# A change to a kernel

A Trainium2 kernel in raw Bass. Each change is traced through the code before it is run; then its result is given, and at the end why.

## The inputs

From the reference program:

~~~python
D_MODEL = 1024
BATCH = 1
SEQ = 1024
DEPTH = 2
GRID_W = 64
CTX_LEN = 256
D_MIX = 1024
HEAD_DIM = 64
EPS = 1e-6
A_GROUPS = 4
A_WIDTH = A_GROUPS * HEAD_DIM
CHUNK = 128
B_HEADS = 8
B_KV_HEADS = 2
B_GROUP = B_HEADS // B_KV_HEADS
B_WIDTH = B_HEADS * HEAD_DIM
B_KV_WIDTH = B_KV_HEADS * HEAD_DIM
Q_BLOCK = 128
ATTN_SCALE = HEAD_DIM ** -0.5
ROPE_THETA = 10000.0
HALF_ROT = HEAD_DIM // 2
ROPE_FREQS = HALF_ROT // 2
C_HEADS = 4
C_WIDTH = C_HEADS * HEAD_DIM
M_CHUNK = 128
F_BIAS_LO = 3.0
F_BIAS_HI = 6.0
SPLIT_SIZES = (A_WIDTH, A_WIDTH, A_WIDTH,
               B_WIDTH, B_KV_WIDTH, B_KV_WIDTH, B_WIDTH,
               C_WIDTH, C_WIDTH, C_WIDTH, C_WIDTH, C_WIDTH, 4 * C_HEADS)
D_IN = 3 * A_WIDTH + 2 * B_WIDTH + 2 * B_KV_WIDTH + 5 * C_WIDTH + 4 * C_HEADS
DEPTH_2 = 1
GLA_HEADS = 4
GLA_DK = 128
GLA_DV = 256
GLA_RANK = 16
GLA_TAU = 16.0
GLA_CHUNK = 64
GLA_QK = GLA_HEADS * GLA_DK
GLA_V = GLA_HEADS * GLA_DV
RET_HEADS = 4
RET_DK = 128
RET_DV = 256
def setup_inputs(seed=0):
    out = dict(first_inputs(seed))
    for name, value in second_inputs(seed + 1).items():
        if name != "x":
            out[name + "_2"] = value
    return out
def setup_inputs(seed=0):
    import zlib
    import numpy as np
    out = dict(_drawn_inputs(seed))
    spreads = {}
    factors = {'b_s': 8.0,
     'g_q': 8.0,
     'g_k': 8.0,
     'g_head': 5.52,
     'b_router_group_2': 3.547,
     'b_router_expert_2': 3.763}
    for name, (base, spread) in spreads.items():
        noise = np.random.default_rng([zlib.crc32(name.encode()), seed]).standard_normal(out[name].shape)
        drawn = base * np.exp(spread * noise) if base else spread * noise
        out[name] = __import__('jax').numpy.asarray(drawn.astype(out[name].dtype))
    for name, factor in factors.items():
        out[name] = (out[name] * factor).astype(out[name].dtype)
    return out
~~~

## The kernel

This version passes the check below. Parts that the changes do not touch are left out, as marked.

~~~python
from contextlib import ExitStack
import numpy as np
import concourse.bass as bass
from concourse import mybir
F32 = mybir.dt.float32
I32 = mybir.dt.int32
U32 = mybir.dt.uint32
ALU = mybir.AluOpType
ACT = mybir.ActivationFunctionType
AX = mybir.AxisListType.X
NC_T = 2
NL_T = 8
NT = NC_T + NL_T
T = NT * 128
ARENA = 53200
# ... lines 16 to 25 left out
    def by(self, *key):
        self.n += self.step
        assert self.at.setdefault(key, self.n) == self.n, key
        return self.sem, self.step
    def of(self, *key):
        return self.sem, (self.at[key] if self.counted else self.at.get(key, 1))
# ... lines 32 to 38 left out
    def seq(self, e, ins):
        self.n += 1
        ins.then_inc(self.sem, 1)
        e.wait_ge(self.sem, self.n)
# ... lines 43 to 51 left out
def bc(ap, n):
    return ap.unsqueeze(len(ap.shape)).broadcast_to(list(ap.shape) + [n])
# ... lines 54 to 56 left out
def mm(e, out, pairs):
    n = len(pairs)
    for i, (l, r) in enumerate(pairs):
        ins = e.matmul(out, l, r, start=(i == 0), stop=(i == n - 1))
    return ins
def turn(e, pairs, idn):
    for o, i in pairs:
        ins = e.transpose(o, i, idn)
    return ins
def tile(t):
    return slice(t * 128, (t + 1) * 128)
def half(g):
    return slice(g * 512, (g + 1) * 512)
class Arena:
    def __init__(self, arena):
        self.arena, self.at = arena, 0
# ... lines 73 to 87 left out
    before = None
# ... lines 89 to 92 left out
        before = u
    next(before, None)
    next(before, None)
def program(nc, I, out):
    with ExitStack() as ctx:
        arena = ctx.enter_context(nc.sbuf_tensor("arena", [128, ARENA], F32))
        psum = ctx.enter_context(nc.psum_tensor("psum", [128, 8, 512], F32))
# ... lines 100 to 116 left out
        P = [psum[:, i, :] for i in range(8)]
# ... lines 118 to 123 left out
        vo, ao, go = own("vector_step"), own("scalar_step"), own("gpsimd_step")
# ... lines 125 to 134 left out
        ident, ones, sel4, bsel, small = al(128), al(128), al(4, 128), al(128), al(64)
# ... lines 136 to 139 left out
        MODs, MOD2 = [al(24, 2), al(24, 2)], al(48, 2)
# ... lines 141 to 165 left out
        def w_ready(name):
            return w_in_[wat[name]].of(name)
        proj, turned, prod = signal("pe_projected"), signal("pe_turned"), signal("pe_multiplied")
        acop, aexp, arst = signal("a_copied"), signal("a_exponentials"), signal("a_rstd")
        vsta, vcop, vmul = signal("v_statistics"), signal("v_copied"), signal("v_products")
        gmul = signal("g_products")
        cv_in = landed("conditions_landed")
        const_in, stage_in = landed("constants_landed"), landed("stage_constants_landed")
        qk_in = landed("rotation_and_gains_landed")
        rows_in = [landed(f"rows_landed{t}") for t in range(NT)]
# ... lines 176 to 220 left out
        def a_inv_root(e, s_, n):
            ao.seq(e, e.activation(s_, s_, ACT.Ln, bias=eps, scale=1.0 / n))
            return e.activation(s_, s_, ACT.Exp, scale=-0.5)
# ... lines 224 to 309 left out
        def a_norm_out(e, l, t, b):
# ... lines 311 to 313 left out
            for j in range(4):
                ins = e.activation(xT[:, j, tile(t)], b[:, tile(j)], ACT.Identity,
                                   bias=mod_of(l)[:, j, v:v + 1], scale=AM[:, j, v:v + 1])
# ... lines 317 to 871 left out
        def a_att(e, l):
            units = att_units(l)
            for u in range(len(units) + 2):
# ... lines 875 to 879 left out
                if u < len(units):
                    n, st = att_tiles(l, u) * 128, sts[:, u % 6, :]
                    if u > 1:
                        e.wait_ge(*turned.of("P", l, u - 2, att_tiles(l, u - 2) // 2 - 1))
                    for r in (1, 0):
                        e.wait_ge(*vsta.of("att", l, u, r))
                        e.activation(Pm[:, u % 2, r * n:(r + 1) * n], att_scores(l, u, r), ACT.Exp, bias=st[:, 2 + r:3 + r],
                                     scale=0.125, accum_out=st[:, 4 + r:5 + r]).then_inc(*aexp.by("att", l, u, r))
# ... lines 888 to 1024 left out
        def a_ml(e, l):
# ... lines 1026 to 1041 left out
            for p, t in enumerate(ML4):
# ... lines 1043 to 1047 left out
                if p == 0:
# ... lines 1049 to 1051 left out
                    e.activation(B, B, ACT.Ln, bias=1.0).then_inc(*aexp.by("soft", l))
# ... lines 1053 to 1079 left out
        def v_gate_rows(e, l):
            e.wait_ge(*acop.of("mlif", l, NT - 1))
            e.wait_ge(*stage_in.of("gates", l))
# ... lines 1083 to 1128 left out
        def pe_gate_cols(e, l):
# ... lines 1130 to 1134 left out
            turn(e, [(cols_bank(c), stack[:, tile(c)]) for c in range(NT)], ident).then_inc(*turned.by("cols", l))
# ... lines 1136 to 1157 left out
        def g_ones(e, l, t):
            e.wait_ge(*proj.of("ml4", l, t))
            e.memset(xs[:, 0:4, 128 * t + 64:128 * t + 65], 1.0).then_inc(*gmul.by("ones", l, t))
# ... lines 1161 to 1171 left out
        def pe_inc(e, l, q):
# ... lines 1173 to 1177 left out
            e.wait_ge(*gmul.of("ones", l, c))
# ... lines 1179 to 1206 left out
        def g_arg(e, l, n):
            for d in range(2):
                a3 = NMb[:, d, :].rearrange("p (h t) -> p h t", h=4)
                e.wait_ge(*stage_in.of("gates", l))
# ... lines 1211 to 1245 left out
        def pe_heads(e, l, n):
            c = tiles_of(l)[n]
            e.wait_ge(*acop.of("mlv", l, c))
            e.wait_ge(*gmul.of("ones", l, ML4[-1]))
# ... lines 1250 to 1270 left out
        def v_heads(e, l, n):
            c, s_ = tiles_of(l)[n], scst[:, n % 2, 0:8]
# ... lines 1273 to 1286 left out
        def v_head_norm(e, l, n):
            e.wait_ge(*gmul.of("sq", l, n))
            e.tensor_reduce(scst[:, n % 2, 8:12], sqb.rearrange("p (h n) -> p h n", h=4), AX, ALU.add
                            ).then_inc(*vsta.by("hn", l, n))
        def a_head_norm(e, l, n):
            e.wait_ge(*vsta.of("hn", l, n))
            a_inv_root(e, scst[:, n % 2, 8:12], 64).then_inc(*arst.by("hn", l, n))
        def g_heads(e, l, n):
# ... lines 1295 to 1297 left out
            if n:
                e.wait_ge(*vsta.of("hn", l, n - 1))
            e.tensor_tensor(sqb, h_, h_, ALU.mult).then_inc(*gmul.by("sq", l, n))
            e.wait_ge(*arst.of("hn", l, n))
# ... lines 1302 to 1306 left out
        def sp_residual(e, l, n):
# ... lines 1308 to 1314 left out
            e.dma_start(xr[:, n % 2, :], rows(l, t)).then_inc(*rows_in[2 + n % 2].by("res", l, t))
# ... lines 1316 to 1343 left out
        def v_gate_diag(e, l, n):
# ... lines 1345 to 1348 left out
            for q in range(2):
# ... lines 1350 to 1352 left out
                e.tensor_tensor(dg[:, q], mid(ident, 4), bc(cols, 128), ALU.mult).then_inc(*vsta.by("gate_row", l, n, q))
        def a_gate_rows(e, l, n):
            for q in range(2):
                e.wait_ge(*prod.of("gate_row", l, n, q))
                e.activation(gtr[:, gates_of(l)[n], half(q)], P[2 + q], ACT.Copy).then_inc(*acop.by("gate_row", l, n, q))
# ... lines 1358 to 1374 left out
        def pe_out(e, l):
# ... lines 1376 to 1379 left out
            def product(n, g, ks):
                if ks[0] == 0:
                    if n == 0:
                        e.wait_ge(*w_ready(("out", l, g)))
# ... lines 1384 to 1434 left out
            turn(e, [(P[4][:, tile(j)], Y[:, ts[0], tile(j)]) for j in range(4)], ident).then_inc(*turned.by("yab", l, 0))
            e.wait_ge(*acop.of("gate_row", l, len(gates_of(l)) - 1, 0))
            turn(e, [(P[2][:, tile(j)], Y[:, ts[0], tile(4 + j)]) for j in range(2)], ident).then_inc(*turned.by("yab", l, 1))
# ... lines 1438 to 1453 left out
            turn(e, [(P[5][:, tile(2 + j)], Y[:, ts[0], tile(6 + j)]) for j in range(2)], ident).then_inc(*turned.by("yc", l))
# ... lines 1455 to 1483 left out
        def a_out(e, l):
# ... lines 1485 to 1491 left out
            def stats(key, t, src, s_):
                if summed:
                    e.wait_ge(*arst.of(*summed[-1]))
                summed.append((key + "s", l, t))
                e.activation(sqo, src, ACT.Square, accum_out=s_).then_inc(*arst.by(key + "s", l, t))
            def root(key, t, s_):
                e.wait_ge(*arst.of(key + "s", l, t))
                a_inv_root(e, s_, 1024).then_inc(*arst.by(key, l, t))
# ... lines 1500 to 1509 left out
            for n in range(N + 1):
# ... lines 1511 to 1516 left out
                if l == DEPTH - 1 and n in (1, 2):
                    e.wait_ge(*rows_in[n - 1].of("ctx2"))
# ... lines 1519 to 1535 left out
        def v_out(e, l):
# ... lines 1537 to 1542 left out
            def gated(n, g):
# ... lines 1544 to 1548 left out
                e.tensor_tensor(xo[:, i, half(g)], P[g], gtr[:, v, half(g)], ALU.mult).then_inc(*vmul.by("outg", l, t, g))
                e.wait_ge(*rows_in[2 + n % 2].of("res", l, t))
# ... lines 1551 to 1569 left out
            def ctx_scale(u):
                e.wait_ge(*arst.of("nin", l, u))
                e.tensor_scalar(Y[:, u, :], Y[:, u, :], sso[:, 1, u:u + 1], None, ALU.mult).then_inc(*vmul.by("norm", l + 1, u))
            for n in range(N + 1):
# ... lines 1574 to 1587 left out
                if n < N:
                    t = ts[n]
                    i, sA, sB = t % 2, sso[:, 0, t:t + 1], sso[:, 1, t:t + 1]
                    if l == DEPTH - 1:
                        e.wait_ge(*arst.of("out", l, t))
                        e.wait_ge(*stage_in.of("g_final", l))
# ... lines 1594 to 1596 left out
                    e.wait_ge(*arst.of("nin", l, t))
# ... lines 1598 to 1614 left out
        mask_at = al.at - 1024
        lmask, AF = al(8, 128), al(8)
        work = al.at
        OT, Yc = al(8, 1024), al(8, 1024)
# ... lines 1619 to 1655 left out
        def due(g, slots, after=0):
            return [(h, i) for h in range(4) for i, s in enumerate(slots) if SLOTS * h + s + after == g]
        def due_next(g, slots, after=0):
# ... lines 1659 to 1675 left out
        def sp_gla_const(e):
            sp_gg_weights(e, 0)
            e.wait_ge(*turned.of("norm", 2, 0, 1))
            e.dma_start(lmask, I["k_lmask"]).then_inc(*stage_in.by("lmask"))
            for t in tiles_of(1):
                e.wait_ge(*stored[t % 2].of(1, t))
        def sp_gla(e):
# ... lines 1683 to 1701 left out
            e.dma_start(OT[:, 0:6, :], OTD).then_inc(*ot_in.by("gla"))
# ... lines 1703 to 1741 left out
        def a_gla_soft(e, h, i):
# ... lines 1743 to 1752 left out
            else:
                e.activation(E, E, ACT.Ln, bias=1.0).then_inc(*aexp.by("soft", h, d))
# ... lines 1755 to 1783 left out
        def pe_gla_tile(e, h, f, q):
            t, w = back_order()[f], weight(("gla", h), 512)
            c0 = 0 if t >= NC_T else 128
            if q == 0:
                if f == 0:
                    e.wait_ge(*w_ready(("gla", h)))
# ... lines 1790 to 1799 left out
        def pe_gla_bgm(e, t, q):
            w = weight(("bgm", 0), 512)
            if q == 0:
                if t < 2:
                    e.wait_ge(*w_ready(("bgm", 0)))
# ... lines 1805 to 1829 left out
        def pe_gla_turn(e, h, f):
            t, b = back_order()[f], tile_bank(f)
            e.wait_ge(*acop.of("gla", h, f))
            turn(e, [(b[:, tile(1)], tmb[:, f % 2, 128:256])] +
                 ([(b[:, tile(0)], tmb[:, f % 2, 0:128])] if t >= NC_T else []), ident).then_inc(*turned.by("gla", h, f))
# ... lines 1835 to 1849 left out
        def pe_gla_kdb(e, h, n):
# ... lines 1851 to 1854 left out
            turn(e, [(P[5][:, 0:128], E[:, tile(c)])], ident).then_inc(*turned.by("kdb", h, n))
# ... lines 1856 to 1884 left out
        def pe_gla_kdf(e, h, c):
# ... lines 1886 to 1892 left out
            turn(e, [(P[4][:, 0:128], KF[:, c % 2, :])], ident).then_inc(*turned.by("kdf", h, c))
# ... lines 1894 to 1973 left out
        def v_gla_scores(e, h, s):
            hf, n = s // 8, s % 8 - 1
            ac3 = gla_half(h, hf)[4]
            if n < 0:
                e.wait_ge(*prod.of("diagonal", h, hf))
                if not (h or hf):
                    e.wait_ge(*stage_in.of("lmask"))
# ... lines 1981 to 1997 left out
        def pe_gla_gg(e, h, i):
            c, part, wg = NC_T + i // 2, i % 2, weight(("gg", h), 256)
            if i == 0:
                e.wait_ge(*w_ready(("gg", h)))
# ... lines 2002 to 2032 left out
        def g_gla_gate(e, h, c):
            if not h and c == NC_T:
                e.wait_ge(*stage_in.of("gnr"))
# ... lines 2036 to 2051 left out
        def a_gla_square(e, h, c):
# ... lines 2053 to 2058 left out
            e.activation(tm[:, c % 2, :], P[3][:, 0:256], ACT.Square, accum_out=s1).then_inc(*arst.by("gla_ss", h, c))
        def a_gla_root(e, h, c):
            s1 = gst[:, c % 2:c % 2 + 1]
            e.wait_ge(*arst.of("gla_ss", h, c))
            a_inv_root(e, s1, 256).then_inc(*arst.by("gla_o", h, c))
        def v_gla_out(e, h, c):
            e.wait_ge(*arst.of("gla_o", h, c))
# ... lines 2066 to 2068 left out
        def pe_gla_out_turn(e, h, c):
# ... lines 2070 to 2073 left out
            turn(e, [(P[4][:, tile(j)], tm[:, c % 2, tile(j)]) for j in range(2)], ident).then_inc(*turned.by("gla_o", h, c))
# ... lines 2075 to 2211 left out
        def merge_free(e, name, n):
            if n >= ring[name]:
                e.wait_ge(*vmul.of("merge", name, n - ring[name]))
        def merge_m(e, name, g, t):
            n, wm = 8 * g + t, weight((name + "m", g), 512)
            if t == 0:
                e.wait_ge(*w_ready((name + "m", g)))
# ... lines 2219 to 2221 left out
        def merge_b(e, name, g, t):
            n, wb = 8 * g + t, weight((name, g), 512)
            if t == 0:
                e.wait_ge(*w_ready((name, g)))
# ... lines 2226 to 2251 left out
        def pe_y2_turn(e, t):
            e.wait_ge(*gmul.of("merge", "br", 8 + t))
            for h in range(2):
                if t:
                    e.wait_ge(*(vcop if h else acop).of("y2", t - 1))
                else:
                    e.wait_ge(*acop.of("gate_row2"))
                turn(e, [(P[7 if h else 3][:, tile(j)], Yc[:, t, tile(4 * h + j)]) for j in range(4)], ident
                     ).then_inc(*turned.by("y2", t, h))
        def a_y2(e, t):
            e.wait_ge(*turned.of("y2", t, 0))
            e.activation(OT[:, 0:4, tile(t)], P[3].rearrange("p (j t) -> p j t", j=4), ACT.Copy).then_inc(*acop.by("y2", t))
        def v_y2(e, t):
            e.wait_ge(*turned.of("y2", t, 1))
            e.tensor_copy(OT[:, 4:8, tile(t)], P[7].rearrange("p (j t) -> p j t", j=4)).then_inc(*vcop.by("y2", t))
        def merge_z(name, n):
            return raw_z[n] if name == "bg" and n < 6 else P[4 + n % ring[name]]
        def a_merge(e, name):
            for n in range(16):
# ... lines 2271 to 2280 left out
                if n >= 2:
                    e.wait_ge(*(vmul if name == "bg" else gmul).of("merge", name, n - 2))
                a_log1p(e, sg2[:, t % 2, :], merge_z(name, n)).then_inc(*aexp.by("merge", name, n))
                e.wait_ge(*vsta.of("merge", name, n))
# ... lines 2285 to 2287 left out
        def v_merge(e, name):
            for n in range(16):
# ... lines 2290 to 2298 left out
                e.wait_ge(*aexp.of("merge", name, n))
                v_logsig(e, s, merge_z(name, n), s).then_inc(*vsta.by("merge", name, n))
# ... lines 2301 to 2304 left out
                e.tensor_tensor(Yc[:, t, half(g)] if name == "bg" else s, P[n % ring[name]], s, ALU.mult
                                ).then_inc(*vmul.by("merge", name, n))
        def g_merge(e, name):
            for n in range(16):
                g, t = n // 8, n % 8
                if name == "br":
                    y_ = Yc[:, t, half(g)]
                    e.wait_ge(*vmul.of("merge", name, n))
                    e.tensor_tensor(y_, y_, sg2[:, t % 2, :], ALU.add).then_inc(*gmul.by("merge", name, n))
# ... lines 2314 to 2322 left out
        def sp_ret(e, h):
# ... lines 2324 to 2328 left out
            if h == 0:
                all_met(e, ("merged", "bg"))
                e.dma_start(rkd, I["k_rkd"]).then_inc(*stage_in.by("rkd"))
# ... lines 2332 to 2334 left out
            e.dma_start(rdm, I["k_rdm"][:, h, :]).then_inc(*stage_in.by("rdm", h))
            e.dma_start(rqd, I["k_rqd"][:, :, h, :]).then_inc(*stage_in.by("ret", h))
# ... lines 2337 to 2342 left out
        def pe_ret_in(e, h):
            w, order = weight(("ret", h), 512), back_order()
            e.wait_ge(*w_ready(("ret", h)))
# ... lines 2346 to 2371 left out
        def a_ret_in(e, h):
            order = back_order()
            for p in range(NT + 1):
                if p < NT:
# ... lines 2376 to 2382 left out
                    ins = e.activation(tmr[:, i, 128:256], P[i][:, 128:256], ACT.Copy, scale=float(128 ** -0.5))
# ... lines 2384 to 2419 left out
        def g_ret_in(e, h):
            order = back_order()
            e.wait_ge(*stage_in.of("ret", 0))
# ... lines 2423 to 2443 left out
        def pe_ret_back(e, h, n):
# ... lines 2445 to 2450 left out
            elif h:
# ... lines 2452 to 2472 left out
        def pe_ret_scores(e, h, c):
# ... lines 2474 to 2476 left out
            elif c >= NC_T + 2:
# ... lines 2478 to 2480 left out
        def pe_ret_gate(e, h, c):
            wg = weight(("rg", h), 256)
            if c == NC_T:
                e.wait_ge(*w_ready(("rg", h)))
            if c > NC_T or h:
                e.wait_ge(*(acop.of("ret_gz", h, c - 1) if c > NC_T else acop.of("ret_gz", h - 1, NT - 1)))
            mm(e, P[5][:, 0:256], [(xnT_2[:, k, tile(c)], wg[:, k, :]) for k in range(8)]).then_inc(*proj.by("rg", h, c))
        def pe_ret_turn(e, h, c):
# ... lines 2489 to 2492 left out
            turn(e, [(P[6 + i][:, tile(j)], tmr[:, i, tile(j)]) for j in range(2)], ident).then_inc(*turned.by("ret_o", h, c))
# ... lines 2494 to 2522 left out
        def v_ret_out(e, h):
            e.wait_ge(*stage_in.of("ret", h))
            v_ret_scores(e, h, NC_T)
            for c in range(NC_T, NT):
# ... lines 2527 to 2540 left out
                e.wait_ge(*arst.of("ret_o", h, c))
                e.wait_ge(*vmul.of("ret_gate", h, c))
                e.scalar_tensor_tensor(o_, o_, s2, g_, ALU.mult, ALU.mult).then_inc(*vmul.by("ret_o", h, c))
        def a_ret_turn(e, h, c):
            e.wait_ge(*turned.of("ret_o", h, c))
            e.activation(OT[:, 2 * h:2 * h + 2, tile(c - NC_T)], P[6 + c % 2][:, 0:256].rearrange("p (j t) -> p j t", j=2),
                         ACT.Copy).then_inc(*acop.by("ret_oT", h, c))
        def a_ret_out(e, h):
            for c in range(NC_T, NT):
# ... lines 2550 to 2554 left out
                elif h:
# ... lines 2556 to 2563 left out
                e.activation(o_, P[2 + i][:, 0:256], ACT.Copy, accum_out=s1).then_inc(*acop.by("ret_o", h, c))
# ... lines 2565 to 2567 left out
                if c > NC_T:
                    e.wait_ge(*arst.of("ret_ss", h, c - 1))
                e.activation(ty, o_, ACT.Square, accum_out=s2).then_inc(*arst.by("ret_ss", h, c))
                e.wait_ge(*arst.of("ret_ss", h, c))
                a_inv_root(e, s2, 256).then_inc(*arst.by("ret_o", h, c))
        def g_ret_out(e, h):
            e.wait_ge(*stage_in.of("ret", h))
# ... lines 2575 to 2579 left out
                    e.wait_ge(*prod.of("ret_o", h, c - 2))
                e.tensor_tensor(QFr[:, i, :].rearrange("p (d t) -> p d t", d=2), mid(qTr[:, ts], 2), rqd, ALU.mult
                                ).then_inc(*gmul.by("ret_q", h, c))
        def pe_ret(e):
            for h in range(4):
                pe_ret_in(e, h)
                pe_ret_out(e, h)
            e.wait_ge(*vsta.of("ret_forth", 3, NT - 2))
            merge_m(e, "br", 0, 0)
            e.wait_ge(*acop.of("ret_gz", 3, NT - 1))
            merge_m(e, "br", 0, 1)
            pe_ret_turn(e, 3, NT - 1)
        def v_ret(e):
            for h in range(4):
                v_ret_in(e, h)
                v_ret_out(e, h)
        def a_ret(e):
            for h in range(4):
                a_ret_in(e, h)
                a_ret_out(e, h)
            a_ret_turn(e, 3, NT - 1)
        def g_ret(e):
            for h in range(4):
                g_ret_in(e, h)
                g_ret_out(e, h)
        al.at = ret_work
        al.at = ret_work + 1024
        xr2, sq2, ss2 = al(2, 1024), al(1024), al(NL_T)
        gtr2 = arena[:, ret_work + 8192 + 2048:ret_work + 8192 + 3072]
        XO = xnT_2.rearrange("p k t -> p (k t)")[:, 0:8192].rearrange("p (t n) -> p t n", t=8)
        gtr3 = xnT_2.rearrange("p k t -> p (k t)")[:, 8192:9216]
        def sp_out2(e):
            load_w(e, ("out2", 0), I["w_out2"][0], 512, proj.of("merge_m", "br", 0, 7))
            load_w(e, ("out2", 1), I["w_out2"][1], 512, proj.of("merge_b", "br", 1, 7))
            e.wait_ge(*acop.of("gate_row2"))
            for t in range(NL_T):
                if t == 2:
                    sp_route(e)
                if t >= 2:
                    e.wait_ge(*vmul.of("out2x", t - 2, 1))
                e.dma_start(xr2[:, t % 2, :], X2[tile(t), :]).then_inc(*rows_in[t % 2].by("res2", t))
            for t in range(NL_T):
# ... lines 2622 to 2674 stand in the diff
            e.wait_ge(*acop.of("logits", u))
            if u:
                e.wait_ge(*vmul.of("logits", u - 1))
# ... lines 2678 to 2702 stand in the diff
                e.wait_ge(*turned.of("logits", u - 1))
            else:
                e.wait_ge(*gmul.of("lgT"))
            for r in (0, 64):
                ins = e.activation(lgT[r:r + 36, :], P[6][r:r + 36, 0:128], ACT.Copy)
            ins.then_inc(*acop.by("logits", u))
        def v_out2(e):
# ... lines 2710 to 2746 stand in the diff
                vo.seq(e, ins)
            def pick_first(oh, val, vmax, m, r_, t_):
                step(e.tensor_tensor(oh, val, bc(vmax, m), ALU.is_equal))
                step(e.tensor_tensor(oh, oh, mid(r_, n), ALU.mult))
                step(e.tensor_reduce(t_, oh, AX, ALU.max))
                step(e.tensor_tensor(oh, oh, bc(t_, m), ALU.is_equal))
            ts = slice(a, b)
            gl, el, g_, x_ = LG[:, ts, 0:4], LG[:, ts, 4:36], go_[:, ts], gx[:, ts]
            m1, m2, oh1, oh2, s_ = em[:, ts], em2[:, ts], OH[:, 0, ts], OH[:, 1, ts], s8[:, :, ts]
            e.wait_ge(*vmul.of("logits", b - 1))
            step(e.tensor_reduce(s_[:, 0], gl, AX, ALU.max))
            pick_first(g_, gl, s_[:, 0], 4, rev[:, 0:4], s_[:, 1])
            e.tensor_tensor(x_, gl, bc(s_[:, 0], 4), ALU.subtract).then_inc(*vsta.by("gx", a))
            step(e.tensor_scalar(g_, g_, -1.0, 1e30, ALU.add, ALU.mult))
            step(e.tensor_copy(m2, el))
            step(e.tensor_tensor(m1.rearrange("p t (g x) -> p (t g) x", g=4), m2.rearrange("p t (g x) -> p (t g) x", g=4),
                                 bc(g_.rearrange("p t g -> p (t g)"), 8), ALU.add))
            step(e.tensor_reduce(s_[:, 4], m1, AX, ALU.max))
            pick_first(oh1, m1, s_[:, 4], 32, rev[:, 4:36], s_[:, 5])
            step(e.scalar_tensor_tensor(m2, oh1, -3e30, m1, ALU.mult, ALU.add))
            step(e.tensor_reduce(s_[:, 6], m2, AX, ALU.max))
            pick_first(oh2, m2, s_[:, 6], 32, rev[:, 4:36], s_[:, 7])
            step(e.tensor_tensor(MS[:, ts], oh1, oh2, ALU.add))
            if a == 0:
                step(e.memset(PS[:, 0, :], 0.0))
            for t in range(a, b):
                ins = e.tensor_tensor(PS[:, t + 1, :], PS[:, t, :], MS[:, t, :], ALU.add)
                if t < b - 1:
                    step(ins)
            ins.then_inc(*vsta.by("chosen", a))
            e.wait_ge(*vsta.of("chosen", a))
        al.at = ret_work
        R, C, nx, fr, Xi, Fi, xst, rq, xe, vx, wf, zero, FX = al(8, 32), *[al(32) for _ in range(12)]
        pj, bs, gs, tmp, cb, cx = al(10, 16), al(2, 36), al(3, 32), al(16, 32), al(16, 15), al(32, 14)
        slT, cmp = al(128), al(32, 32)
        assert al.at <= ret_work + 4096
        al.at = ret_work + 4104
        wr, br, rev, tri, iota, tokid, tk, thr = al(8, 36), al(36), al(36), al(128), al(128), al(8), al(2, 8), al(16)
        rb, dl, LG, go_, gx, PS = al(2, 36), al(2, 36), al(8, 36), al(8, 4), al(8, 4), al(9, 32)
        foldb = al(32)
        late = al.at
# ... lines 2788 to 2790 left out
        em, em2, OH, MS, lgT, foldl = al(8, 32), al(8, 32), al(2, 8, 32), al(8, 32), al(128), al(36)
# ... lines 2792 to 2795 left out
        xg = [XG[:, i, :] for i in range(3)] + [Yc[:, 1, :]]
# ... lines 2797 to 2801 left out
        at_xgu, at_xdn = [ret_work, ret_work + 4096], [work + 8192 + 6144, mask_at]
        first_gu = wat[("gu", 0)]
        def sp_route(e):
            e.dma_start(br, I["b_router"].partition_broadcast(128)).then_inc(*stage_in.by("b_router"))
            e.dma_start(rev, I["k_rev"]).then_inc(*stage_in.by("k_rev"))
            e.dma_start(tri, I["k_tri"]).then_inc(*stage_in.by("k_tri"))
            e.dma_start(iota, I["k_iota"]).then_inc(*stage_in.by("k_iota"))
            e.dma_start(tokid, I["k_tokid"]).then_inc(*stage_in.by("k_tokid"))
            e.dma_start(wr, I["w_router"]).then_inc(*stage_in.by("route"))
        def pe_route(e):
            b = P[4]
            e.wait_ge(*vsta.of("chosen", 5))
            e.wait_ge(*vcop.of("hn", NL_T - 1))
            e.matmul(b[:, 0:256], tri, MS.rearrange("p t x -> p (t x)"), start=True, stop=False)
            e.matmul(b[:, 0:256], ones, PS[:, 0:8, :].rearrange("p t x -> p (t x)"), start=False, stop=True)
            ins = e.matmul(b[:, 256:288], ones, PS[:, 8, :], start=True, stop=True)
            ins.then_inc(*prod.by("ranks"))
            e.wait_ge(*vsta.of("gate_row3"))
            for j in range(8):
                ins = e.matmul(P[6 + j // 4][:, tile(j % 4)], ones, dg3[:, j, :], start=True, stop=True)
# ... lines 2822 to 2830 left out
        def a_route(e):
# ... lines 2832 to 2837 left out
            for g in range(2):
                e.activation(gtr3[:, half(g)], P[6 + g], ACT.Copy)
            e.wait_ge(*prod.of("slots"))
            e.activation(slT, P[5][:, 0:128], ACT.Copy).then_inc(*acop.by("slots"))
        def g_route(e):
# ... lines 2843 to 2851 left out
            e.wait_ge(*stage_in.of("route"))
# ... lines 2853 to 2870 left out
        def v_route(e):
            def step(ins):
                vo.seq(e, ins)
            step(e.tensor_reduce(foldb, ident.rearrange("p (j x) -> p x j", j=4), AX, ALU.add))
            v_logits(e, NL_T - 1)
            v_choose(e, 5, 8)
            e.tensor_tensor(s8[:, 8, :], s8[:, 6, :], s8[:, 4, :], ALU.subtract).then_inc(*vsta.by("second"))
            for j in range(8):
                ins = e.tensor_scalar(dg3[:, j, :], ident, MOD2[:, 40 + j, 0:1], None, ALU.mult)
# ... lines 2880 to 2885 left out
            step(e.tensor_tensor(cx, bc(C, 14), mid(thr[:, 1:15], 32), ALU.is_gt))
# ... lines 2887 to 2894 left out
            r_, e_, x_, b_, q_, s_, g_, d_, row, z_ = [pj[:, n, :] for n in range(10)]
# ... lines 2896 to 2904 left out
            step(e.tensor_tensor(cb, bc(r_, 15), mid(thr[:, 0:15], 16), ALU.is_ge))
# ... lines 2906 to 2908 left out
            step(e.tensor_tensor(tmp, mid(FX, 16), bc(q_, 32), ALU.is_le))
            step(e.tensor_reduce(s_, tmp, AX, ALU.add))
            step(e.tensor_scalar(g_, b_, 2.0, None, ALU.is_ge))
            step(e.tensor_tensor(d_, s_, e_, ALU.subtract))
            step(e.tensor_tensor(d_, d_, g_, ALU.mult))
            step(e.tensor_tensor(s_, e_, d_, ALU.add))
# ... lines 2915 to 2917 left out
            step(e.tensor_tensor(BL, mid(iota[:, 0:32], 16), bc(s_, 32), ALU.is_equal))
            step(e.tensor_tensor(BL, BL, bc(tk.rearrange("p j t -> p (j t)"), 32), ALU.mult))
            for hf in range(2):
                ns = slice(8 * hf, 8 * hf + 8)
                e.tensor_tensor(SL[:, ns], mid(iota, 8), bc(row[:, ns], 128), ALU.is_equal).then_inc(*vmul.by("slots", hf))
            step(e.tensor_scalar(rq, Fi, nX, None, ALU.mult))
            step(e.tensor_scalar(FX, Xi, nF, None, ALU.mult))
            step(e.tensor_tensor(cmp, mid(FX, 32), bc(rq, 32), ALU.is_lt))
# ... lines 2926 to 2933 left out
            step(e.tensor_tensor(cmp, mid(FX, 32), bc(rq, 32), ALU.is_lt))
# ... lines 2935 to 2947 left out
        xb = [Yc[:, 2 + i, :].rearrange("p (k t) -> p k t", k=8) for i in range(2)]
        yo = [Yc[:, 4 + i, :] for i in range(2)]
        hd = [Yc[:, 0, 256 * i:256 * i + 256] for i in range(2)]
        hT = [Yc[:, 0, 512 + 256 * i:768 + 256 * i].rearrange("p (f t) -> p f t", f=2) for i in range(2)]
        def sp_experts(e):
            freed = [proj.of("merge_m", "br", 1, 7), proj.of("out2", 7, 0), proj.of("out2", 7, 1)]
            e.wait_ge(*proj.of("logits", NL_T - 1))
            for n in range(NB):
# ... lines 2956 to 2961 left out
                e.dma_start(arena[:, at_dn[n % 4]:at_dn[n % 4] + 2048], I["w_dn"][tile(n), :]).then_inc(*dn_in[n % 4].by(n))
# ... lines 2963 to 2974 left out
        def g_further_down(e, n):
            if n >= 2:
                e.wait_ge(*prod.of("down", n - 2, 1))
            e.indirect_dma_start(arena[:, at_xdn[n % 2]:at_xdn[n % 2] + 2048], None, I["w_dn"], rows_of(widx, n),
# ... lines 2979 to 3003 left out
        def pe_up(e, n):
            gu, x_, b = weight(("gu", n), 512), xb[n % 2], P[2 + n % 2]
            at = e.value_load(base[0:1, n:n + 1], min_val=0, max_val=ARENA - 4096)
            e.wait_ge(*w_ready(("gu", n)))
# ... lines 3008 to 3018 left out
        def pe_hidden(e, n):
# ... lines 3020 to 3023 left out
            turn(e, [(b[:, tile(f)], hd[i][:, tile(f)]) for f in range(2)], ident).then_inc(*turned.by("hidden", n))
# ... lines 3025 to 3050 left out
        def a_turn(e, n):
# ... lines 3052 to 3054 left out
            for j in range(4):
                ins = e.activation(xb[n % 2][:, j, :], P[0][:, tile(j)], ACT.Identity, bias=MOD2[:, 24 + j, 0:1],
                                   scale=AF[:, j:j + 1])
            ins.then_inc(*acop.by("x", n))
        def a_experts(e):
            a_turn(e, 0)
            a_turn(e, 1)
            for n in range(NB + 1):
                if n < NB:
# ... lines 3064 to 3066 left out
                    e.activation(sg[n % 2], P[2 + n % 2][:, 0:256], ACT.Exp, scale=-1.0).then_inc(*aexp.by("up", n))
# ... lines 3068 to 3110 left out
        def sp_final(e):
# ... lines 3112 to 3114 left out
            for t in range(NL_T):
                e.dma_start(Yc[:, t, :], YB[tile(t), :]).then_inc(*y1_in[t].by(t))
                e.dma_start(OT[:, t, :], YB[tile(NL_T + t), :]).then_inc(*y2_in[t].by(t))
                if t == 0:
                    e.dma_start(nfr, I["norm_final"].partition_broadcast(128)).then_inc(*stage_in.by("nfr"))
            for t in range(NL_T):
                e.wait_ge(*vmul.of("final", t))
                e.dma_start(out[tile(t), :], Yc[:, t, :]).then_inc(*fin_out.by(t))
            e.wait_ge(*fin_out.of(NL_T - 1))
        def a_final(e):
            for i in range(NL_T + 2):
                if i < NL_T:
                    e.wait_ge(*y1_in[i].of(i))
                    e.activation(Yc[:, i, :], Yc[:, i, :], ACT.Copy, scale=w12[:, 0, i:i + 1]).then_inc(*acop.by("first", i))
                if 1 <= i <= NL_T:
# ... lines 3130 to 3133 left out
                    a_inv_root(e, r, 1024).then_inc(*arst.by("final", t))
        def v_final(e):
            for i in range(NL_T + 2):
                if i < NL_T:
# ... lines 3138 to 3141 left out
                    e.tensor_tensor(y, y, XO[:, i, :], ALU.add).then_inc(*vmul.by("final_x", i))
                if i >= 2:
                    t = i - 2
                    e.wait_ge(*arst.of("final", t))
                    if t == 0:
                        e.wait_ge(*stage_in.of("nfr"))
# ... lines 3148 to 3436 left out
~~~

## The check

Each version is built for the chip and then run in the instruction-level simulator with its race detector on. The run must end, and the outputs must be finite and agree with the reference within bounds. A version can fail by a data race, a semaphore race, a deadlock, NaN or inf, wrong values, a read of memory that it has not written, or a refusal by the build. The simulator fills memory that was never written with NaN and refuses most reads of bytes that still belong to an earlier tile.

## Change 1, to the kernel above

~~~diff
--- before.py
+++ after.py
@@ -2622,53 +2622,58 @@
                 e.wait_ge(*vmul.of("hn", t))
                 e.dma_start(HN[tile(t), :], Yc[:, t, :]).then_inc(*hn_out[t].by(t))
         OB = [P[1:3], [P[0], P[3]]]
+        wgain, wshift, shift = [arena[:, mask_at + 288 * i:mask_at + 288 * i + 288].rearrange("p (k n) -> p k n", k=8)
+                                for i in range(2)] + [arena[:, mask_at + 576:mask_at + 612]]
         def pe_out2(e):
             w = [weight(("out2", g), 512) for g in range(2)]
-            for t in range(NL_T + 1):
-                if t < NL_T:
-                    for g in range(2):
+            for t in range(NL_T):
+                for g in range(2):
+                    if t >= 2:
+                        e.wait_ge(*vmul.of("out2g", t - 2, g))
+                    elif t:
+                        e.wait_ge(*acop.of("y2", NL_T - 1))
+                        e.wait_ge(*vcop.of("y2", NL_T - 1))
+                    else:
+                        e.wait_ge(*w_ready(("out2", g)))
+                        e.wait_ge(*vmul.of("merge", "br", 13 + g))
+                    if g == 0:
+                        e.wait_ge(*acop.of("y2", t))
+                        e.wait_ge(*vcop.of("y2", t))
+                    mm(e, OB[t % 2][g], [(OT[:, k, tile(t)], w[g][:, k, :]) for k in range(8)]
+                       ).then_inc(*proj.by("out2", t, g))
+                    if g == 0:
+                        if t == 0:
+                            pe_y2_turn(e, NL_T - 1)
                         if t >= 2:
-                            e.wait_ge(*vmul.of("out2g", t - 2, g))
-                        elif t:
-                            e.wait_ge(*acop.of("y2", NL_T - 1))
-                            e.wait_ge(*vcop.of("y2", NL_T - 1))
-                        else:
-                            e.wait_ge(*w_ready(("out2", g)))
-                            e.wait_ge(*vmul.of("merge", "br", 13 + g))
-                        if g == 0:
-                            e.wait_ge(*acop.of("y2", t))
-                            e.wait_ge(*vcop.of("y2", t))
-                        mm(e, OB[t % 2][g], [(OT[:, k, tile(t)], w[g][:, k, :]) for k in range(8)]
-                           ).then_inc(*proj.by("out2", t, g))
-                        if t == 0 and g == 0:
-                            pe_y2_turn(e, NL_T - 1)
-                        if g == 0 and t >= 2:
-                            pe_logits(e, t - 2)
-                else:
-                    pe_logits(e, t - 2)
-                if t >= 2:
-                    pe_logits_turn(e, t - 2)
+                            pe_logits_turn(e, t - 2)
+                        if t:
+                            pe_x2_turn(e, t - 1)
+                if t == 1:
+                    e.wait_ge(*vsta.of("router"))
+                    for k in range(8):
+                        ins = e.matmul(P[6][:, 128:164], ones, wshift[:, k, :], start=(k == 0), stop=(k == 7))
+                    ins.then_inc(*prod.by("shift"))
                 if t:
-                    pe_hn_turn(e, t - 1)
+                    pe_logits(e, t - 1)
+            pe_logits_turn(e, NL_T - 2)
+            pe_x2_turn(e, NL_T - 1)
             pe_logits(e, NL_T - 1)
             pe_logits_turn(e, NL_T - 1)
-        def pe_hn_turn(e, u):
-            e.wait_ge(*vmul.of("hn", u))
+        def pe_x2_turn(e, u):
             for h in range(2):
+                e.wait_ge(*vmul.of("out2x", u, h))
                 if u:
                     e.wait_ge(*(vcop if h else acop).of("hn", u - 1))
-                turn(e, [(P[4 + h][:, tile(j)], Yc[:, u, tile(4 * h + j)]) for j in range(4)], ident
+                turn(e, [(P[4 + h][:, tile(j)], XO[:, u, tile(4 * h + j)]) for j in range(4)], ident
                      ).then_inc(*turned.by("hn", u, h))
         def pe_logits(e, u):
-            if u == 0:
-                e.wait_ge(*stage_in.of("route"))
-            else:
+            if u:
                 e.wait_ge(*acop.of("logits", u - 1))
             e.wait_ge(*acop.of("hn", u))
             e.wait_ge(*vcop.of("hn", u))
             for k in range(8):
                 r = 64 * (k % 2)
-                ins = e.matmul(P[6][r:r + 36, 0:128], wr[:, k, :], OT[:, k, tile(u)], start=(k < 2), stop=(k >= 6))
+                ins = e.matmul(P[6][r:r + 36, 0:128], wgain[:, k, :], OT[:, k, tile(u)], start=(k < 2), stop=(k >= 6))
             ins.then_inc(*proj.by("logits", u))
         def pe_logits_turn(e, u):
             e.wait_ge(*vsta.of("foldl"))
@@ -2678,25 +2683,26 @@
             e.matmul(P[7][:, 36 * u:36 * u + 36], lgT, foldl, start=True, stop=True).then_inc(*turned.by("logits", u))
         def a_out2(e):
             a_y2(e, NL_T - 1)
-            for t in range(NL_T + 1):
+            for t in range(NL_T):
                 if t >= 2:
                     a_logits(e, t - 2)
                 if t:
-                    u = t - 1
-                    e.wait_ge(*turned.of("hn", u, 0))
-                    for j in range(4):
-                        ins = e.activation(OT[:, j, tile(u)], P[4][:, tile(j)], ACT.Identity,
-                                           bias=MOD2[:, 24 + j, 0:1], scale=AF[:, j:j + 1])
-                    ins.then_inc(*acop.by("hn", u))
-                if t < NL_T:
-                    s_ = ss2[:, t:t + 1]
-                    e.wait_ge(*vmul.of("out2x", t, 1))
-                    if t:
-                        e.wait_ge(*arst.of("out2s", t - 1))
-                    e.activation(sq2, XO[:, t, :], ACT.Square, accum_out=s_).then_inc(*arst.by("out2s", t))
-                    e.wait_ge(*arst.of("out2s", t))
-                    a_inv_root(e, s_, 1024).then_inc(*arst.by("out2", t))
+                    a_x2(e, t - 1)
+                if t == NL_T - 1:
+                    a_logits(e, t - 1)
+                s_ = ss2[:, t:t + 1]
+                e.wait_ge(*vmul.of("out2x", t, 1))
+                if t:
+                    e.wait_ge(*arst.of("out2s", t - 1))
+                e.activation(sq2, XO[:, t, :], ACT.Square, accum_out=s_).then_inc(*arst.by("out2s", t))
+                if t == NL_T - 1:
+                    a_x2(e, t)
+                e.wait_ge(*arst.of("out2s", t))
+                a_inv_root(e, s_, 1024).then_inc(*arst.by("out2", t))
             a_logits(e, NL_T - 1)
+        def a_x2(e, u):
+            e.wait_ge(*turned.of("hn", u, 0))
+            e.activation(OT[:, 0:4, tile(u)], P[4].rearrange("p (j t) -> p j t", j=4), ACT.Copy).then_inc(*acop.by("hn", u))
         def a_logits(e, u):
             e.wait_ge(*proj.of("logits", u))
             if u:
@@ -2710,37 +2716,41 @@
             e.tensor_tensor(foldl, ident[:, 0:36], ident[:, 64:100], ALU.add).then_inc(*vsta.by("foldl"))
             v_y2(e, NL_T - 1)
             e.wait_ge(*acop.of("gate_row2"))
-            for t in range(NL_T + 1):
-                if t < NL_T:
-                    for g in range(2):
-                        e.wait_ge(*proj.of("out2", t, g))
-                        e.tensor_tensor(XO[:, t, half(g)], OB[t % 2][g], gtr2[:, half(g)], ALU.mult
-                                        ).then_inc(*vmul.by("out2g", t, g))
-                        e.wait_ge(*rows_in[t % 2].of("res2", t))
-                        e.wait_ge(*vmul.of("out2g", t, g))
-                        e.tensor_tensor(XO[:, t, half(g)], XO[:, t, half(g)], xr2[:, t % 2, half(g)], ALU.add
-                                        ).then_inc(*vmul.by("out2x", t, g))
-                if t == NL_T:
-                    v_logits(e, NL_T - 2)
-                if t:
-                    u = t - 1
-                    e.wait_ge(*turned.of("hn", u, 1))
-                    for j in range(4):
-                        ins = e.tensor_scalar(OT[:, 4 + j, tile(u)], P[5][:, tile(j)],
-                                              AF[:, 4 + j:5 + j], MOD2[:, 28 + j, 0:1], ALU.mult, ALU.add)
-                    ins.then_inc(*vcop.by("hn", u))
-                if t < NL_T:
-                    s_ = ss2[:, t:t + 1]
-                    e.wait_ge(*arst.of("out2", t))
-                    e.tensor_scalar(Yc[:, t, :], XO[:, t, :], s_, None, ALU.mult).then_inc(*vmul.by("hn", t))
-                    if t >= 2:
-                        v_logits(e, t - 2)
-                    if t == NL_T - 2:
-                        v_choose(e, 0, 5)
+            for t in range(NL_T):
+                for g in range(2):
+                    e.wait_ge(*proj.of("out2", t, g))
+                    e.tensor_tensor(XO[:, t, half(g)], OB[t % 2][g], gtr2[:, half(g)], ALU.mult
+                                    ).then_inc(*vmul.by("out2g", t, g))
+                    e.wait_ge(*rows_in[t % 2].of("res2", t))
+                    e.wait_ge(*vmul.of("out2g", t, g))
+                    e.tensor_tensor(XO[:, t, half(g)], XO[:, t, half(g)], xr2[:, t % 2, half(g)], ALU.add
+                                    ).then_inc(*vmul.by("out2x", t, g))
+                    if g == 0 and t:
+                        v_x2(e, t - 1)
+                if t == 0:
+                    e.wait_ge(*stage_in.of("route"))
+                    e.tensor_tensor(wgain, wr, bc(AF, 36), ALU.mult)
+                    e.tensor_tensor(wshift, wr, bc(MOD2[:, 24:32, 0], 36), ALU.mult).then_inc(*vsta.by("router"))
+                if t == 1:
+                    e.wait_ge(*prod.of("shift"))
+                    vo.seq(e, e.tensor_tensor(shift, P[6][:, 128:164], br, ALU.add))
+                if t >= 2:
+                    v_logits(e, t - 2)
+                if t == NL_T - 1:
+                    v_logits(e, t - 1)
+                    v_x2(e, t)
+                e.wait_ge(*arst.of("out2", t))
+                e.tensor_scalar(Yc[:, t, :], XO[:, t, :], ss2[:, t:t + 1], None, ALU.mult).then_inc(*vmul.by("hn", t))
+                if t == NL_T - 2:
+                    v_choose(e, 0, 5)
+        def v_x2(e, u):
+            e.wait_ge(*turned.of("hn", u, 1))
+            e.tensor_copy(OT[:, 4:8, tile(u)], P[5].rearrange("p (j t) -> p j t", j=4)).then_inc(*vcop.by("hn", u))
         def v_logits(e, u):
-            e.wait_ge(*stage_in.of("route"))
             e.wait_ge(*turned.of("logits", u))
-            e.tensor_tensor(LG[:, u, :], P[7][:, 36 * u:36 * u + 36], br, ALU.add).then_inc(*vmul.by("logits", u))
+            e.wait_ge(*arst.of("out2", u))
+            e.scalar_tensor_tensor(LG[:, u, :], P[7][:, 36 * u:36 * u + 36], ss2[:, u:u + 1], shift, ALU.mult, ALU.add
+                                   ).then_inc(*vmul.by("logits", u))
         def v_choose(e, a, b):
             n = b - a
             def step(ins):
~~~

### Trace

**Step 1, the diff by hunk.**
- New views: `wgain`, `wshift` (288 columns each, `p (k n)`, k=8, n=36) and `shift` (36 columns), at `mask_at`, `mask_at+288`, `mask_at+576`.
- `pe_out2`: eight trips instead of nine. `pe_x2_turn(t-1)` sits between the two products, and `pe_logits(t-1)` follows them. At t=1 there is a new group into `P[6][:, 128:164]`, with `vsta "router"` waited and `prod "shift"` incremented.
- `pe_x2_turn` transposes `XO` instead of `Yc`, into P4 and P5. `pe_logits` uses `wgain` and loses its wait on `stage_in "route"`.
- `a_out2`: `a_x2` copies P4 into `OT[:, 0:4]` without the affine; the order changes on the last trip.
- `v_out2`: `v_x2` copies P5; it forms `wgain`, `wshift` and `shift`; `v_logits` becomes scale by `ss2` plus `shift`.

**Step 2, arithmetic.** The old operand was `AF*(x*s) + MOD2[24+j]`, multiplied by `wr`, then plus `br`. The new one is s·Σ(`wr*AF`)x + Σ(`wr*MOD2`) + `br`. The token's s stands on the partition in `P[7]`, because `lgT` is the stationary operand, so `ss2[:, u:u+1]` is a legal per-partition scalar. `ones` as stationary puts the column sum of `wshift` on all 128 partitions, so `shift` is already broadcast. `HN` still stores `XO*s`. The formula agrees.

**Step 3, space and first writers.** The three views end at `mask_at+612`. By `mask_at = al.at - 1024` and `lmask, AF = al(8, 128), al(8)`, `lmask` starts at `mask_at+1024` and `AF` at `mask_at+2048`, so no view touches `AF`. `at_xdn[1]` is `mask_at`, but its gather takes its rows from `widx`, an index of the routing; the lines producing it are left out. The earlier tenant of these 612 columns is also out of sight. `wr` and `br` are read after `e.wait_ge(*stage_in.of("route"))`, the last DMA of `sp_route`, so the full count covers both.
Could that wait hang? SP calls `sp_route` before its t=2 wait on `out2x(0,1)`, and DVE waits for it only after its own `out2x(0,1)`. No cycle. The writer of `AF` is in left-out lines; the removed code read it too.

**Step 4, same-engine hazards on DVE.** `wgain` carries no increment, `wshift` carries `router`. Both run on VectorE, a strict FIFO queue, the second behind the first, and they write disjoint bytes. PE waits for `router` before the shift group, and `pe_logits(0)` follows it on PE. `shift` goes through `vo.seq`, so later `v_logits` calls read a finished value. `ss2` is covered by `e.wait_ge(*arst.of("out2", u))`.

**Step 5, first trips.**
PE t=0: products into P1 and P2, with the y2 turn between them. PE t=1: product into P0, `pe_x2_turn(0)` behind `out2x(0,0)` and `out2x(0,1)`, product into P3, wait `router`, shift group into P6, then `pe_logits(0)`.
DVE t=0: both halves, `router`, then `hn 0`. DVE t=1: `out2g(1,0)`, `out2x(1,0)`, `v_x2(0)` giving `vcop hn 0`, `out2g(1,1)`, `out2x(1,1)`, wait `shift`, read `P[6][:, 128:164]`.
ACT t=1: `a_x2(0)` giving `acop hn 0`, then square and root.
Nothing here is circular.

**Step 6, is the new P6 read ordered against the next P6 writer?** PE continues after the shift group with `pe_logits(0)`. For u=0 the `if u:` branch is skipped, so its waits are only `acop.of("hn", 0)` and `vcop.of("hn", 0)`. Both increments come before the shift read: ACT's does not involve it, and DVE issues `v_x2(0)` inside the g=0 half, ahead of the `prod "shift"` wait. No wait on PE stands for the completion of the shift read.
`pe_logits(0)` writes `P[6][r:r+36, 0:128]` with r=0 and 64. Those rows touch all four quadrants of bank 6. The DVE read covers 128 partitions of the same bank. The bytes are disjoint, but the Trainium skill's PSUM page states that two engines on one bank × quadrant at once raise `PSUM_COLLISION`, even at disjoint columns.

**Step 7, do they really meet in time?** After the product into P3, DVE still has `out2g(1,1)` and `out2x(1,1)`, each over 512 fp32 columns, then the read. PE has eight 36-column matmuls, then eight 128-column ones. Both hang on the same `proj out2(1,1)`, and the logits writes can fall upon or before the DVE read. Either way no semaphore fixes the order.
The neighbouring code guards exactly this case: `pe_logits_turn` waits `vmul.of("logits", u - 1)` before writing other columns of P7. P6 has no such counterpart.

**Step 8, could the value also be spoiled?** `start=True` in the logits clears written-bits over the bank, not data, and the shift group is already closed. Columns 128:164 are not rewritten, so no wrong value follows from the bits.

**Step 9, middle and last trips.** t=2: `pe_logits_turn(0)` needs `acop logits 0`, the first thing ACT does at t=2 after `proj logits 0`. `pe_logits(1)` waits `acop logits 0`, which guards ACT's P6 read. `x2_turn(1)` waits for the copies of u=0 out of P4 and P5.
t=7: `logits_turn(5)` needs `vmul logits 4`, from DVE t=6. After the loop, `logits_turn(6)` needs `acop logits 6` (ACT's extra call) and `vmul logits 5` (DVE t=7). `v_logits(6)` then releases, `x2_turn(7)` feeds `a_x2(7)` and `v_x2(7)`, and `logits(7)` and its turn follow. `v_choose(0, 5)` at t=6 needs `vmul logits 4`, done just before. No deadlock.

**Step 10, remaining reuse.** `OT` tile u is overwritten only after `turned hn u`, which PE issues behind the product reading that tile. `XO` half 1 may be written while half 0 is transposed; the bytes differ. The `P[5]` copies are one-input PSUM reads into SBUF, and `v_logits` has one PSUM tensor input. Operands are legal.

**Step 11, weighing.** The only fault found is the unordered pair on PSUM bank 6: DVE's shift read against PE's `pe_logits(0)`. It lies at t=1. The expected failure is a PSUM bank conflict, reported as a data race. The residual chance of passing is that the detector looks at bytes only, or that the accesses miss one another.

Verdict before the run: it fails with a data race (chance of passing: 27 in 100).

### Result

The version failed with a data race.

~~~text
PsumBankConflict: PSUM bank conflict (core 0): DVE READ(psum) and the earlier PE WRITE(psum) both use PSUM bank 6, partitions 0-31, and nothing orders them: the earlier instruction is PE instruction #8217 and engine DVE is only synchronized with PE instructions through #8210.
Prior Instruction I-11852 :  PE Matmult out=[dt.float32@psum_set+3072:[[4096, 36], [1, 128]]] in=[dt.float32@arena_set+31032:[[53200, 128], [1, 128]], dt.float32@arena_set+23048:[[53200, 128], [1, 36]]] start_tensor_calc=False stop_tensor_calc=True tile_size=(128, 64) tile_position=(0, 0) 
Current Instruction I-23417 : DVE TensorTensor wait:S[pe_multiplied]>=748 out=[dt.float32@arena_set+23408:[[53200, 128], [1, 36]]] in=[dt.float32@psum_set+3200:[[4096, 128], [1, 36]], dt.float32@arena_set+45664:[[53200, 128], [1, 36]]] op=AluOpType.add  update:S[vector_step]++1
~~~

## Trying a fix

Step 6 found it: PE #8217, the k=6 write of `pe_logits(0)`, and DVE's `shift` read share bank 6, while DVE knows PE only through #8210, the shift group's end. PE needs the read's completion before `pe_logits(0)`; a `vsta` key, waited once at t=1, supplies it.

~~~diff
--- before.py
+++ after.py
@@ -2654,4 +2654,5 @@
                         ins = e.matmul(P[6][:, 128:164], ones, wshift[:, k, :], start=(k == 0), stop=(k == 7))
                     ins.then_inc(*prod.by("shift"))
+                    e.wait_ge(*vsta.of("router_shift"))
                 if t:
                     pe_logits(e, t - 1)
@@ -2734,5 +2735,6 @@
                 if t == 1:
                     e.wait_ge(*prod.of("shift"))
-                    vo.seq(e, e.tensor_tensor(shift, P[6][:, 128:164], br, ALU.add))
+                    e.tensor_tensor(shift, P[6][:, 128:164], br, ALU.add).then_inc(*vsta.by("router_shift"))
+                    e.wait_ge(*vsta.of("router_shift"))
                 if t >= 2:
                     v_logits(e, t - 2)
~~~

The `shift` read now completes before PE starts `pe_logits(0)`, and ACT's later read of bank 6 follows through `proj`. No cycle arises: before that read DVE needs only products, turns and the shift group, all issued earlier on PE, and the residual rows. The extra `vsta` count is assigned in DVE's program order. The remaining risk is a second fault hidden behind this one, such as the earlier tenant of the new views or rounding in the router's choice. Chance of passing: 85 in 100.

The patched version passed the check.

The pass confirms that `vsta "router_shift"` orders the `shift` read before `pe_logits(0)`. It is a cure, though not run on a chip. PE gives up issuing those matmuls beside the read; the same wait in `pe_logits` at u=0 would also serve. The forecast's "DVE needs only products, turns and the shift group" and residual rows is false: before the read DVE also waits for `acop "gate_row2"`, `stage_in "route"` and `arst "out2"` 0.

## Why change 1 failed

Bank and 32-partition quadrant decide, not columns: the Trainium skill's PSUM page forbids two engines there at once. Before the change DVE had no read of P6 in this stage; ACT's read was guarded by `acop.of("logits", u - 1)`. On a chip (not run) an overlap would raise `PSUM_COLLISION` and could spoil the read; in the failing version nothing prevents it.

The trace in hindsight. The real cause was reached, and step 6 decided it.

Step 7 is loose in "Both hang on the same `proj out2(1,1)`": PE issues that product and follows it by queue order, without a wait on `proj`, and `pe_logits(0)` waits for `acop` and `vcop` of `"hn"` 0; of the two, DVE alone waits for the product's semaphore. The lack of order stands. Step 6's "Both increments come before the shift read" holds for DVE's alone: nothing orders ACT's copy in `a_x2(0)` against the read. Its conclusion, that no wait on PE stands for the read, is right.

The result settles step 11's doubt whether "the detector looks at bytes only": it objects by bank. Step 3 left the earlier tenant of the 612 columns and the writer of `AF` to left-out lines. The patched version keeps those views, so its check found no fault there.

To carry over. When a change parks a new PSUM result in spare columns of a bank already in use, check that the new write and the new read are each ordered against every access by another engine to that bank in a 32-partition quadrant that both touch, even though the columns are disjoint. Here the missing order was the next PE write behind the new DVE read.
